# A change to a kernel

A Trainium2 kernel in raw Bass. Each change is traced through the code before it is run; then its result is given, and at the end why.

## The inputs

From the reference program:

~~~python
D_MODEL = 1024
BATCH = 1
SEQ = 128
DEPTH = 2
DEC_BATCH = 1
DEC_SEQ = 128
PAST_LEN = 128
GRID_W = 64
EPS = 1e-6
MIN_GATE = 1e-30
ROPE_BASE = 10000.0
Q_BLOCK = 128
H_DA = 8
DA_QK = 32
DA_V = 64
H_RET = 4
RET_DK = 64
RET_DV = 64
RET_CHUNK = 64
H_HG = 4
HG_DK = 64
HG_DV = 64
HG_CHUNK = 16
D_DA_QK = H_DA * 2 * DA_QK
D_DA_V = H_DA * DA_V
D_RET_QK = H_RET * RET_DK
D_RET_V = H_RET * RET_DV
D_HG_K = H_HG * HG_DK
D_HG_V = H_HG * HG_DV
IN_SPLITS = (D_DA_QK, D_DA_QK, D_DA_V,
             D_RET_QK, D_RET_QK, D_RET_V, D_RET_V,
             D_HG_K, D_HG_K, D_HG_K, D_HG_V, D_HG_V)
D_IN = 2 * D_DA_QK + D_DA_V + 2 * D_RET_QK + 2 * D_RET_V + 3 * D_HG_K + 2 * D_HG_V
D_MIX = D_DA_V + D_RET_V + D_HG_V
N_EXPERTS = 16
N_GROUPS = 4
EXPERTS_PER_GROUP = 4
TOP_K = 2
D_EXPERT = 512
MASKED_SCORE = -2.0
kernel_name = "hybrid_diffusion_prefix_step"
~~~

The reference program's inputs, by name, type and shape:

~~~text
x_prompt: float32 [1, 128, 1024]
x_sample: float32 [1, 128, 1024]
cache_k: float32 [1, 2, 128, 8, 2, 32]
cache_v: float32 [1, 2, 128, 8, 64]
state_ret: float32 [1, 2, 2, 4, 64, 64]
state_hgrn: float32 [1, 2, 2, 4, 64, 64]
c: float32 [1, 1024]
c_ctx: float32 [1024]
w_in: float32 [2, 1024, 3840]
w_out: float32 [2, 1024, 1024]
w_ada: float32 [2, 1024, 6144]
b_ada: float32 [2, 6144]
norm_mix: float32 [2, 1024]
norm_ffn: float32 [2, 1024]
da_qnorm: float32 [2, 32]
da_knorm: float32 [2, 32]
da_lambda: float32 [2, 4, 32]
da_subln: float32 [2, 64]
ret_decay: float32 [2, 2, 4]
ret_norm: float32 [2, 64]
hg_lb: float32 [2, 256]
hg_norm: float32 [2, 64]
w_router: float32 [1024, 16]
router_bias: float32 [16]
w_gate: float32 [2, 16, 1024, 512]
w_up: float32 [2, 16, 1024, 512]
w_down: float32 [2, 16, 512, 1024]
~~~

## The kernel

This version passes the check below. Parts that the changes do not touch are left out, as marked.

~~~python
import itertools
import math
from contextlib import ExitStack
import numpy as np
import concourse.bass as bass
from concourse import mybir
from concourse.alu_op_type import AluOpType as ALU
P = 128
D = 1024
KC = D // P
L = 2
NG = 2
D_IN = 3840
NH, DQ, DV = 8, 32, 64
HR, DR = 4, 64
# ... lines 16 to 22 left out
BLK = 512
# ... lines 24 to 32 left out
def host_constants():
# ... lines 34 to 49 left out
    at = [(32 * (2 * a + h), g) for h in range(2) for a in range(2) for g in range(NG)]
    c["pickm"] = np.stack([t == row + g for row, g in at], 1)
    at = [(32 * j, g) for j in range(4) for g in range(NG)]
# ... lines 53 to 63 left out
    c["lami"] = np.tile(np.array([[a, 1.0 - a] for a in li]).reshape(1, -1), (P, 1))
    return {k: np.ascontiguousarray(v, dtype=np.float32) for k, v in c.items()}
class Ledger:
# ... lines 67 to 69 left out
        self.count, self.found, self.where, self.turn = {}, {}, "start", 0
    def made(self, sem, label=None, n=1):
        key = (sem, self.where)
        self.count[key] = self.count.get(key, 0) + n
        if label is not None:
            self.found[(self.place(), *label)] = (sem, self.where, self.count[key])
        return self.where, self.count[key]
# ... lines 77 to 84 left out
        if where[0] in "TA":
# ... lines 86 to 92 left out
class Counts:
    def __init__(self, led, sem):
        self.led, self.sem, self.l, self.t = led, sem, 0, 0
        self.cum = {0: 0}
        self.last = None
# ... lines 98 to 106 left out
    def before(self, sem, l=None):
        return self.value(sem, f"L{self.l if l is None else l}", 0)
    def of(self, *label, l=None):
        return self.sem(self.find(label, l)[0])
    def at(self, *label, l=None):
        return self.value(*self.find(label, l))
    def makes(self, *label):
        self.last = (label[0], *self.led.made(label[0], label))
# ... lines 115 to 117 left out
    def claim(self, b):
        where, n = self.led.made(f"bank{b}_claim")
        t = self.led.totals
        for w in SECTIONS:
            t[(f"bank{b}_free", w)] = t.get((f"bank{b}_full", w), 0)
        return self.value(f"bank{b}_free", where, n - 1)
    def fills(self, b, *label):
        self.led.made(f"bank{b}_full", label)
        return self.sem(f"bank{b}_full")
    def freed(self, read, *label):
        sem, where, n = self.find(read)
# ... lines 129 to 131 left out
        self.last = (sem, where, n)
        return self.sem(sem)
    def bank(self, *read):
        return int(self.find(read)[0][4])
    def loads(self, s):
        where, n = self.led.made(f"slot{s}_turn")
# ... lines 138 to 141 left out
def build(nc, io, known, final=False):
# ... lines 143 to 145 left out
    led = Ledger(known)
    led.final = final
    ap = io["ap"]
    v = nc.vector
    with ExitStack() as ctx:
        sems = {}
        def S(name):
            if name not in sems:
                sems[name] = ctx.enter_context(nc.semaphore(name))
            return sems[name]
        def sb(name, *shape):
            return ctx.enter_context(nc.sbuf_tensor(name, [P, *shape], f32))
        ps = ctx.enter_context(nc.psum_tensor("ps", [P, 8, BLK], f32))
# ... lines 159 to 163 left out
        modX, modG = sb("modX", BLK), sb("modG", L, BLK)
        modTs = sb("modT", L, 4, KC, NG)
        C = {n: sb("c_" + n, a.shape[1]) for n, a in io["consts"].items()}
# ... lines 167 to 170 left out
        wqk, lamp = sb("wqk", 2, DQ), sb("lamp", 4, DQ)
        subln, rnorm, hnorm = sb("subln", DV), sb("rnorm", DR), sb("hnorm", DR)
        rdec, rdecH = sb("rdec", 2 * HR), sb("rdecH", 2, HR // 2)
# ... lines 174 to 176 left out
        lam, lams = sb("lam", 8), sb("lams", 2)
        decT, decin, decend = sb("decT", HR, P), sb("decin", 2, HR // 2, P), sb("decend", HR, 2)
        stat = sb("stat", NG, 64)
        sq, t1, nsq = sb("sq", D), sb("t1", D), sb("nsq", BLK)
# ... lines 181 to 184 left out
        e2 = sb("e2", 2, BLK)
# ... lines 186 to 204 left out
        seat, seatG, seatT = (pf[:, 4 * D + i * NG * P:4 * D + (i + 1) * NG * P].rearrange("p (g s) -> p g s", g=NG) for i in range(3))
        rows = xs[:].rearrange("p g (k q) -> p g k q", k=KC)
# ... lines 207 to 213 stand in the diff
            return a.rearrange("p h (n z b) -> p h n z b", z=2, b=1 << lv)[:, :, :, z]
# ... lines 215 to 219 left out
            return tots[:, base:base + HR * NG * n].rearrange("p (h g n) -> p h g n", h=HR, g=NG)
        def passes(g):
# ... lines 222 to 234 stand in the diff
        block = ctx.enter_context(nc.Block())
        def one(i):
            return slice(i, i + 1)
# ... lines 238 to 297 left out
        def _(pe):
# ... lines 299 to 301 left out
            def mm(*a, **k):
                ins = nc.tensor.matmul(*a, **k)
                return ins
# ... lines 305 to 321 left out
            def bank_of_transposes(label, sources, b=None):
# ... lines 323 to 325 left out
                pe.wait_ge(S(f"bank{b}_free"), c.claim(b))
# ... lines 327 to 330 left out
                last.then_inc(c.fills(b, *label), 1)
            def by_feature(stage, rows):
                transposed(stage, rows)
                copied(stage)
            def transposed(stage, rows):
                for g in range(NG):
                    pe.wait_ge(c.of(rows, g), c.at(rows, g))
                    xv = xs[:, g].rearrange("p (q k) -> p k q", k=KC)
                    for h in range(2):
                        bank_of_transposes((stage + "T", g, h), [xv[:, 4 * h + k, :] for k in range(4)])
            def copied(stage):
                for g in range(NG):
                    for h in range(2):
                        pe.wait_ge(c.of(stage + "S", g, h), c.at(stage + "S", g, h))
            for b in range(8):
                pe.sem_inc(c.makes(f"bank{b}_free"), 1)
            pe.wait_ge(c.of("silT"), c.at("silT"))
            ada_done = [0, 0]
            def ada_step(l, what, k):
                b = 1
                if k == 0:
                    pe.wait_ge(S(f"bank{b}_free"), c.claim(b))
# ... lines 353 to 359 left out
                if k == KC - 1:
                    last.then_inc(c.fills(b, "ada", l, what), 1)
# ... lines 362 to 366 left out
            for l in range(L):
                c.l = l
                led.where = f"L{l}"
                def modulation_by_feature(l, norm, b=0):
                    pe.wait_ge(c.of("modX", l, norm), c.at("modX", l, norm))
                    pe.wait_ge(S(f"bank{b}_free"), c.claim(b))
                    mv = modX[:].rearrange("p (q k) -> p k q", k=KC)
                    for k in range(KC):
                        for h in range(2):
                            last = mm(ps[64 * h:64 * h + 64, b, 4 * k:4 * k + 4], mv[:, k, :], C["pickm"][:, 4 * h:4 * h + 4], start=True, stop=True)
                            if k < KC - 1:
# ... lines 378 to 401 stand in the diff
                    for g in range(NG):
                        pe.wait_ge(c.of(f"hn1S{g}", 1), c.at(f"hn1S{g}", 1))
                turn_of_banks = itertools.cycle((2, 3, 0))
                def next_bank():
                    b = next(turn_of_banks)
                    pe.wait_ge(S(f"bank{b}_free"), c.claim(b))
                    return b
                def by_head(name, p, ss):
# ... lines 410 to 418 left out
                    last.then_inc(c.fills(b, "projP", name, p), 1)
                    if p:
                        owed.extend(ss)
                def by_head_pair(a, ss):
# ... lines 423 to 429 left out
                    last.then_inc(c.fills(b, "projP", "r", a), 1)
                    if a:
                        owed.extend(ss)
                def by_token(name, g, half, ss, b=None):
# ... lines 434 to 438 left out
                    if half:
                        last.then_inc(c.fills(b, "projP", name, g), 1)
# ... lines 441 to 443 left out
                def diagonal(g):
# ... lines 445 to 447 left out
                    pe.wait_ge(S(f"bank{b}_free"), c.claim(b))
                    for h in range(HR):
                        last = mm(ps[:, b, h * P:(h + 1) * P], X[:, h, tok(g)], Y[:, h, tok(g)], start=True, stop=True)
                    last.then_inc(c.fills(b, "hD", g), 1)
# ... lines 452 to 537 left out
                def ret_values(g):
# ... lines 539 to 549 left out
                    last.then_inc(c.fills(b, "ro", g), 1)
# ... lines 551 to 590 left out
                        level(0, 4)
                        level(1, 4)
# ... lines 593 to 599 stand in the diff
                by_token("v", 0, 1, ss, b)
                hg_values(0)
# ... lines 602 to 632 left out
                ret_values(0)
                ret_values(1)
# ... lines 635 to 643 stand in the diff
                    for g in range(NG):
                        b = 4 + 2 * (n % 2) + g
                        pe.wait_ge(S(f"bank{b}_free"), c.claim(b))
# ... lines 647 to 657 stand in the diff
                pe.wait_ge(c.of("picks", 0), c.at("picks", 0))
                pe.wait_ge(S("bank2_free"), c.claim(2))
                mm(ps[:, 2, 0:NG * NE], step_pattern(1, 1), rt[:, 13].rearrange("p g e -> p (g e)"), start=True, stop=True)
# ... lines 661 to 672 stand in the diff
                pe.wait_ge(S("rounds"), l + 2)
                c.cum[l + 1] = count_of_rounds(pe, l + 1)
                with pe.Fori(c.cum[l], c.cum[l + 1]) as r:
                    c.t = r
                    led.where = f"T{l}"
                    for t in range(TURNS):
                        led.turn = t
                        pe.wait_ge(c.of("seat", 0), c.at("seat", 0))
                        for half in range(2):
                            pe.wait_ge(S(f"bank{half}_free"), c.claim(half))
# ... lines 683 to 685 left out
                            last.then_inc(c.fills(half, "xT", half), 1)
                        for i in range(2):
                            pe.wait_ge(S(f"bank{2 + i}_free"), c.claim(2 + i))
                            for half in range(2):
                                pair = [slot(), slot()]
                                pe.wait_ge(c.of("xTs", half), c.at("xTs", half))
# ... lines 692 to 699 left out
                            last.then_inc(c.fills(2 + i, "gu", i), 1)
# ... lines 701 to 705 left out
                        for h in range(2):
                            pe.wait_ge(S(f"bank{2 + h}_free"), c.claim(2 + h))
                        for half in range(2):
                            pair = [slot(), slot()]
                            rows_of = [ring[:, s].rearrange("p k n -> p (k n)").rearrange("p (k n) -> p k n", k=KE // 2) for s in pair]
                            for h in range(2):
# ... lines 712 to 719 left out
                                if half:
                                    last.then_inc(c.fills(2 + h, "yP", h), 1)
# ... lines 722 to 724 left out
                        for h in range(2):
                            pe.wait_ge(c.of("ys", h), c.at("ys", h))
                            for g in range(NG):
# ... lines 728 to 736 stand in the diff
            c = Counts(led, S)
            led.where = "start"
            tt, ts, stt = v.tensor_tensor, v.tensor_scalar, v.scalar_tensor_tensor
            step = ["dve_step"]
            def st(ins, *label):
                ins.then_inc(c.makes(*(label or (step[0],))), 1)
                dve.wait_ge(S(c.last[0]), c.last_value())
            def red(out, in_, op=ALU.add):
                return v.tensor_reduce(out=out, in_=in_, axis=AX, op=op)
# ... lines 746 to 759 left out
            for l in range(L):
# ... lines 761 to 767 left out
                def modulation_by_feature(l, norm):
                    dve.wait_ge(c.of("modT", l, norm), c.at("modT", l, norm))
                    b = c.bank("modT", l, norm)
                    both = modTs[:, l, 2 * norm:2 * norm + 2]
                    tt(both.rearrange("p a k g -> p k a g"), ps[:, b, 0:2 * KC * NG].rearrange("p (k a g) -> p k a g", a=2, g=NG),
                       badaTs[:, l, 2 * norm:2 * norm + 2].rearrange("p a (k o) -> p k a o", o=1).broadcast_to([P, KC, 2, NG]), ALU.add).then_inc(c.freed(("modT", l, norm)), 1)
                    dve.wait_ge(S(c.last[0]), c.last_value())
                    st(stt(out=modTs[:, l, 2 * norm + 1], in0=modTs[:, l, 2 * norm + 1], scalar=1.0, in1=nrmTs[:, l, norm].rearrange("p (k o) -> p k o", o=1).broadcast_to([P, KC, NG]), op0=ALU.add, op1=ALU.mult), "modS", l, norm)
# ... lines 776 to 787 left out
                if l == 0:
# ... lines 789 to 809 left out
                    st(tt(lbt[:, 0], lbin[:, 0], lbin[:, 0], ALU.subtract))
                    st(tt(lbt[:, 1], bound, lbin[:, 0], ALU.subtract))
# ... lines 812 to 839 stand in the diff
                    E, R = e2[:, p], F[:, 2 * p:2 * p + 2, :].rearrange("p h t -> p (h t)")
                    dve.wait_ge(c.of("projP", "f", p), c.at("projP", "f", p))
                    b = c.bank("projP", "f", p)
                    ts(E, ps[:, b], -80.0, None, ALU.max).then_inc(c.freed(("projP", "f", p), "zc", p), 1)
# ... lines 844 to 847 left out
                    for hl in range(2):
                        h = 2 * p + hl
                        for d, to in enumerate((X, Y)):
                            q = slice(64 * d, 64 * d + 64)
                            lab = ("hk", p) if (hl and d) else ()
# ... lines 853 to 873 left out
                def evac_block(name):
                    dve.wait_ge(c.of("projP", name, 0), c.at("projP", name, 0))
                    b = c.bank("projP", name, 0)
                    v.tensor_copy(proj[:, 0, T_OF[name]:T_OF[name] + BLK], ps[:, b]).then_inc(c.freed(("projP", name, 0), "projS", name, 0), 1)
                    dve.wait_ge(S(c.last[0]), c.last_value())
                def diagonal(g):
# ... lines 880 to 882 left out
                    tt(A[:, g], ps[:, b].rearrange("p (h t) -> p h t", h=HR), C["ident"][:].rearrange("p (o t) -> p o t", o=1).broadcast_to([P, HR, P]), ALU.mult).then_inc(c.freed(("hD", g)), 1)
                    dve.wait_ge(S(c.last[0]), c.last_value())
                def level(g, lv):
# ... lines 886 to 892 left out
                    for r in range(2):
                        bank = 4 + 2 * g + r
                        at = (2 * lv + r) * 64
                        mask = C["masks"][:, at:at + 64].bitcast(mybir.dt.int32).rearrange("p (o n b) -> p o n b", o=1, b=b).broadcast_to([P, HR, 64 // b, b])
                        lab = ("hA", g, lv) if r else ()
# ... lines 898 to 903 left out
                    st(v.tensor_copy(F[64:128, :, tok(g)], second[64:128, :, tok(g)]), "hM", g)
                def queries_and_keys(g):
# ... lines 906 to 912 left out
                    for r in range(2):
                        lab = ("qkn", g) if (not g and r) else ()
# ... lines 915 to 924 left out
                def group_norm(read, n, w, g, at, base):
# ... lines 926 to 932 left out
                    tt(out, ps[:, b, 0:m].rearrange("p (h d) -> p h d", h=n), sums.rearrange("p (h o) -> p h o", o=1).broadcast_to([P, n, 64]), ALU.mult).then_inc(c.freed(read), 1)
# ... lines 934 to 944 left out
                def query_columns(g):
                    dve.wait_ge(c.of("daqT", g), c.at("daqT", g))
                    v.tensor_copy(qT[:, g], ps[:, c.bank("daqT", g)].rearrange("p (m t) -> p m t", m=4)).then_inc(c.freed(("daqT", g), "qT", g), 1)
# ... lines 948 to 957 left out
                def differences(g, p):
# ... lines 959 to 965 left out
                    for hd in range(n // 2):
# ... lines 967 to 969 left out
                        lab = ("wP", g, p) if hd == n // 2 - 1 else ()
                        st(stt(out=first, in0=second, scalar=inv[:, i0 + 1:i0 + 2], in1=first, op0=ALU.mult, op1=ALU.add), *lab)
                def ret_decayed(g):
                    for hl in range(2):
                        dve.wait_ge(c.of("rS", g, hl), c.at("rS", g, hl))
                        pick = lambda a: a.rearrange("p (hp hl) t -> p hl hp t", hl=2)[:, hl]
                        lab = ("rA", g) if hl else ()
                        tt(pick(rA[:, g]), ps[:, 4 + 2 * g + hl, 0:256].rearrange("p (h t) -> p h t", h=2), pick(decT[:]), ALU.mult).then_inc(c.freed(("rS", g, hl), *lab), 1)
                        dve.wait_ge(S(c.last[0]), c.last_value())
                gates(0)
# ... lines 980 to 987 stand in the diff
                for lv in range(NLV):
                    if lv == 4:
                        evac_block("b")
                    for g in range(NG):
# ... lines 992 to 998 stand in the diff
                gated_norm("ho", hnorm, 1, 28, 768, T_GG)
# ... lines 1000 to 1009 left out
                dve.wait_ge(c.of("decin"), c.at("decin"))
# ... lines 1011 to 1015 left out
                dve.wait_ge(c.of("decend"), c.at("decend"))
                tt(kd[:, 0].rearrange("p h (r d) -> p h r d", r=2), ps[:, c.bank("rkd"), 0:256].rearrange("p (h o d) -> p h o d", h=HR, o=1).broadcast_to([P, HR, 2, DR]), decend[:].rearrange("p h (r o) -> p h r o", o=1).broadcast_to([P, HR, 2, DR]), ALU.mult).then_inc(c.freed(("rkd",), "rkdS"), 1)
                dve.wait_ge(S(c.last[0]), c.last_value())
                ret_decayed(0)
                ret_decayed(1)
# ... lines 1021 to 1026 stand in the diff
                        dve.wait_ge(c.of("mixT", g, h), c.at("mixT", g, h))
                        b = c.bank("mixT", g, h)
                        v.tensor_copy(hnT[:, 4 * h:4 * h + 4, g * P:(g + 1) * P], ps[:, b].rearrange("p (k t) -> p k t", k=4)).then_inc(c.freed(("mixT", g, h), "mixS", g, h), 1)
                        dve.wait_ge(S(c.last[0]), c.last_value())
# ... lines 1031 to 1037 stand in the diff
                        lab = ("x1", g) if n == 3 else ()
# ... lines 1039 to 1046 stand in the diff
                st(ts(rt[:, 3], rt[:, 0], 1.0, None, ALU.add))
                st(v.reciprocal(sc, rt[:, 3]))
# ... lines 1049 to 1080 left out
                for g in range(NG):
                    for h in range(2):
                        if (2 * g + h) % 2:
                            dve.wait_ge(c.of("rows", g, h), c.at("rows", g, h))
                            b = c.bank("rows", g, h)
                            v.tensor_copy(xs[:, g, h * BLK:(h + 1) * BLK], ps[:, b]).then_inc(c.freed(("rows", g, h), "rowsS", g, h), 1)
# ... lines 1087 to 1096 left out
                for i in range(1, NG * P // SLOTS):
                    st(ts(need[:, i:i + 1], need[:, 0:1], float(i * SLOTS), None, ALU.is_gt))
# ... lines 1099 to 1106 stand in the diff
                    led.where = f"T{l}"
                    step[0] = "dve_turn"
# ... lines 1109 to 1131 left out
                    ts(seatno[:], seatno[:], -float(SLOTS), None, ALU.add).then_inc(S("later_seats"), 1)
                    dve.wait_ge(S("later_seats"), r + 1)
                step[0] = "dve_step"
                led.where = f"A{l}"
# ... lines 1136 to 1142 stand in the diff
                        lab = ("x2", g) if h else ()
                        st(tt(x[:, g, sl], x[:, g, sl], t1[:, 0:BLK], ALU.add), *lab)
        @block.scalar
        def _(acte):
            c = Counts(led, S)
            led.where = "start"
            def st(ins, *label):
                ins.then_inc(c.makes(*(label or (step[0],))), 1)
                acte.wait_ge(S(c.last[0]), c.last_value())
            act_ = nc.scalar.activation
            step = ["act_step"]
            def ex_(out, in_, scale=1.0, **k):
                return act_(out, in_, AF.Exp, scale=scale, **k)
# ... lines 1156 to 1159 left out
            def evac(read, out, *label, fn=None):
                acte.wait_ge(c.of(*read), c.at(*read))
                b = c.bank(*read)
                src = ps[:, b]
# ... lines 1164 to 1170 stand in the diff
            st(ex_(sile[:].rearrange("p g k -> p (g k)"), condT[:].rearrange("p g k -> p (g k)"), -1.0), "sile", 0)
            led.found[(led.where, "sile")] = led.found[(led.where, "sile", 0)]
            acte.wait_ge(c.of("begin_dma"), c.at("begin_dma"))
            for l in range(L):
# ... lines 1175 to 1177 left out
                def squares(stage):
                    for g in range(NG):
                        if stage == "xn1":
                            acte.wait_ge(S("x2"), c.before("x2"))
# ... lines 1182 to 1185 left out
                def store(dst, src):
                    acte.dma_start(dst, src).then_inc(S("stored"), 16)
                    led.made("stored", ("stored",), 16)
                squares("xn1")
                acte.wait_ge(S("stored"), c.before("stored"))
                def modulation(l, what, norm):
                    if l and not norm:
                        acte.wait_ge(c.of("modT", 0, 1), c.at("modT", 0, 1))
                    evac(("ada", l, what), modX[:], "modX", l, norm)
# ... lines 1195 to 1204 left out
                if l == 0:
# ... lines 1206 to 1213 left out
                    acte.wait_ge(c.of("lbd", L - 1), c.at("lbd", L - 1))
                    for l_ in range(L):
                        st(ex_(lbin[:, l_], lbt[:, l_]), "lbe", l_)
# ... lines 1217 to 1243 stand in the diff
                    for g in range(NG):
                        acte.wait_ge(c.of("projS", block_, g), c.at("projS", block_, g))
# ... lines 1246 to 1253 left out
                def exponentials(g, p):
# ... lines 1255 to 1257 left out
                    for j in range(4):
# ... lines 1259 to 1261 left out
                        lab = ("expd", g, p) if j == 3 else ()
                        ins.then_inc(c.freed(("score", g, p, j), *lab), 1)
# ... lines 1264 to 1274 left out
                for p in range(2):
                    acte.wait_ge(c.of("zc", p), c.at("zc", p))
                    st(ex_(e2[:, p], e2[:, p], -1.0), "ze", p)
                for p in range(2):
# ... lines 1279 to 1291 stand in the diff
                    rstd(g, slice(32, 64), DQ, ("qkr", g))
                squares_of(HR, 28, "ho", 0)
# ... lines 1294 to 1300 stand in the diff
                rstd(1, slice(32, 64), DQ, ("qkr", 1))
# ... lines 1302 to 1320 left out
                squares_of(HR, 24, "ro", 1)
# ... lines 1322 to 1338 stand in the diff
                shifted("hn2", 1)
                evac(("router",), None, "rexp", fn=lambda src: ex_(rt[:, 0].rearrange("p g e -> p (g e)"), src[:, 0:NG * NE], -1.0))
                acte.wait_ge(c.of("stored"), c.at("stored"))
# ... lines 1342 to 1345 left out
                with acte.Fori(c.cum[l], c.cum[l + 1]) as r:
# ... lines 1347 to 1349 left out
                    for t in range(TURNS):
# ... lines 1351 to 1354 left out
                        st(ex_(ge, ps[:, 2], -1.0), "gexp")
                        evac(("actT",), None, "actTs", fn=lambda src: nc.scalar.copy(actT, src.rearrange("p (k s) -> p k s", k=KE)))
# ... lines 1357 to 1365 stand in the diff
            acte.dma_start(ap["o_ys"][0], x[:, 1]).then_inc(S("stored"), 16)
            acte.wait_ge(S("stored"), c.value("stored", "end", 0) + 32)
        @block.gpsimd
        def _(pool):
# ... lines 1370 to 1387 left out
            for l in range(L):
                c.l = l
                led.where = f"L{l}"
                if l:
                    for g in range(NG):
                        pool.wait_ge(c.of("mixed", g, l=l - 1), c.at("mixed", g, l=l - 1))
# ... lines 1394 to 1407 left out
                for dst, src in loads:
                    pool.dma_start(dst, src).then_inc(S("params"), 16)
# ... lines 1410 to 1426 left out
                for lv in range(NLV):
                    b = 1 << lv
                    for g in range(NG):
                        for r in range(2):
                            pool.wait_ge(c.of("hS", g, lv, r), c.at("hS", g, lv, r))
# ... lines 1432 to 1437 stand in the diff
        "w_router", "router_bias", "w_gate", "w_up", "w_down"]
_OUTS = [("o_yp", (1, P, D)), ("o_ys", (1, P, D)), ("o_k", (1, L, P, NH, 2, DQ)), ("o_v", (1, L, P, NH, DV)),
         ("o_ret", (1, L, 2, HR, DR, DR)), ("o_hg", (1, L, 2, HR, DR, DR))]
def kernel(**inputs):
# ... lines 1442 to 1448 left out
    for nth in range(3):
        nc = bacc.Bacc("TRN2", target_bir_lowering=False, num_devices=1)
        dram = {n: nc.dram_tensor(n, a.shape, mybir.dt.from_np(a.dtype), kind="ExternalInput").ap() for n, a in arrays.items()}
# ... lines 1452 to 1457 stand in the diff
    return tuple(r.results[0]["out_" + n] for n, _ in _OUTS)
~~~

## The check

Each version is built for the chip and then run in the instruction-level simulator with its race detector on. The run must end, and the outputs must be finite and agree with the reference within bounds. A version can fail by a data race, a semaphore race, a deadlock, NaN or inf, wrong values, a read of memory that it has not written, or a refusal by the build. The simulator fills memory that was never written with NaN and refuses most reads of bytes that still belong to an earlier tile. The race detector takes semaphore waits and drains, with what follows from them, as order. Queue order serves between TensorE's matmuls and transposes, except in the row-tile case below; on another engine it does not order a compute instruction's write after an earlier compute instruction's read, whatever the distance. It also counts as data races, when nothing orders them, two engines on one PSUM bank and 32-partition quadrant, reads included; two matmuls from different row tiles of one tiling mode into one bank and quadrant; and two Pool instructions in which different Q7 cores both read or both write the same 16 partitions, the cores being counted from each operand's start partition. A wait on an engine's compute instruction covers its earlier compute instructions. Most reads of SBUF or PSUM bytes last written under another tensor's name are refused, padding included.

## Change 1, to the kernel above

~~~diff
--- before.py
+++ after.py
@@ -207,7 +207,8 @@
         gbuf1 = xy[:].rearrange("p a h t -> p a (h t)")
         gbuf2 = eP[:].rearrange("p a n -> p (a n)")[:, 0:NG * D].rearrange("p (g n) -> p g n", g=NG)
         swish_of = {"gg": sq[:, 0:BLK].rearrange("p (g n) -> p g n", g=NG), "rg": sq[:, BLK:D].rearrange("p (g n) -> p g n", g=NG)}
-        zero = e2[:, 0]
+        zero = e2[:, 0, 0:BLK // 2]
+        zeros = zero.bitcast(mybir.dt.bfloat16)
         def tok(g):
             return slice(g * P, (g + 1) * P)
         def half_blocks(a, lv, z):
@@ -222,13 +223,14 @@
             return (0,) if g == 0 else (0, 1)
         def eslot(g, p):
             return 0 if g == 0 else 1 - p
+        gates_out = ap["gates"]
         w_in = ap["w_in"].rearrange("l (p k) n -> p l k n", k=KC)
         w_ada = ap["w_ada"].rearrange("l (p k) (v n) -> p l k v n", k=KC, n=D)
         w_out = ap["w_out"].rearrange("l (p k) n -> p l k n", k=KC)
-        ADA = {"x": (0, 1), "y": (3, 4), "g": (2, 5)}
+        ADA = {"x": (0, 1), "g": (2, 5), "y": (3, 4)}
         EARLY = [(0, "x", k) for k in range(KC)]
-        LATER = [[(0, "y", k) for k in range(KC)] + [(0, "g", k) for k in range(KC)] + [(1, "x", k) for k in range(KC)],
-                 [(1, "y", k) for k in range(KC)] + [(1, "g", k) for k in range(KC)]]
+        LATER = [[(0, "g", k) for k in range(KC)] + [(0, "y", k) for k in range(KC)] + [(1, "x", k) for k in range(KC)],
+                 [(1, "g", k) for k in range(KC)] + [(1, "y", k) for k in range(KC)]]
         w_gate = ap["w_gate"].rearrange("l e (p k) f -> p (l e) k f", k=KC)
         w_up = ap["w_up"].rearrange("l e (p k) f -> p (l e) k f", k=KC)
         w_down = ap["w_down"].rearrange("l e (p k) d -> p (l e) k d", k=KE)
@@ -378,24 +380,15 @@
                                 pay(last)
                     last.then_inc(c.fills(b, "modT", l, norm), 1)
                 if l == 0:
-                    for step in EARLY[0:2]:
+                    for step in EARLY[0:5]:
                         ada_step(*step)
                     pe.wait_ge(c.of("begin_dma"), c.at("begin_dma"))
                     transposed("hn1", "xn1")
-                    for step in EARLY[2:]:
+                    for step in EARLY[5:]:
                         ada_step(*step)
                     modulation_by_feature(0, 0)
                 else:
                     transposed("hn1", "xn1")
-                def spread_gate(a):
-                    for g in range(NG):
-                        for h in range(2):
-                            b = 2 * g + h
-                            pe.wait_ge(S(f"bank{b}_free"), c.claim(b))
-                            j = NG * (2 * a + h) + g
-                            last = mm(ps[:, b, :], C["pickg"][:, j:j + 1].broadcast_to([P, P]), modG[:, l, :], start=True, stop=True)
-                            last.then_inc(c.fills(b, "gateP", a, g, h), 1)
-                pe.wait_ge(c.of("later_dma"), c.at("later_dma"))
                 if l:
                     copied("hn1")
                 else:
@@ -593,7 +586,7 @@
                 ada_behind("b")
                 level(0, 6)
                 level(1, 6)
-                modulation_by_feature(l, 1, next(turn_of_banks))
+                pe.wait_ge(c.of("later_dma"), c.at("later_dma"))
                 pe.wait_ge(c.of("params"), c.at("params"))
                 ss = open_block("v")
                 b = by_token("v", 0, 0, ss)
@@ -635,9 +628,8 @@
                 da_weights(1, 1)
                 end_state(0, "r", T_RV)
                 ada_steps(len(LATER[l]))
-                pe.wait_ge(c.of("bias"), c.at("bias"))
+                modulation_by_feature(l, 1, next(turn_of_banks))
                 da_values(1, 1)
-                spread_gate(0)
                 by_feature("mix", "mixed")
                 for n in range(4):
                     ss = [slot(), slot()]
@@ -647,11 +639,18 @@
                         last = sweep(ps[:, b, 0:256], lambda k: hnT[:, k, g * P:(g + 1) * P], lambda k: ring[:, ss[k // KH], k % KH, 0:256], KC)
                         last.then_inc(c.fills(b, "out", n, g), 1)
                     owed.extend(ss)
-                by_feature("hn2", "xn2")
+                transposed("hn2", "xn2")
+                pe.wait_ge(c.of("zeroed"), c.at("zeroed"))
+                for b in range(4, 8):
+                    pe.wait_ge(S(f"bank{b}_free"), c.claim(b))
+                    mm(ps[:, b, :], zeros[:, 0:P], zeros[:, 0:BLK], start=True, stop=False, skip_group_check=True)
+                copied("hn2")
                 pe.wait_ge(S(f"bank{2}_free"), c.claim(2))
                 for g in range(NG):
                     last = sweep(ps[:, 2, g * NE:(g + 1) * NE], lambda k: hnT[:, k, g * P:(g + 1) * P], lambda k: wrt[:, k, :], KC)
                 last.then_inc(c.fills(2, "router"), 1)
+                if l + 1 < L:
+                    modulation_by_feature(l + 1, 0)
                 for g in range(NG):
                     for h in range(2):
                         bank_of_transposes(("rows", g, h), [hnT[:, 4 * h + k, g * P:(g + 1) * P] for k in range(4)])
@@ -661,12 +660,6 @@
                 for d in range(2):
                     last = mm(ps[:, 2, NG * NE:2 * NG * NE], step_pattern(d, 0), rt[:, 13].rearrange("p g e -> p (g e)"), start=(d == 0), stop=(d == 1))
                 last.then_inc(c.fills(2, "ahead"), 1)
-                if l + 1 < L:
-                    modulation_by_feature(l + 1, 0)
-                pe.wait_ge(c.of("zeroed"), c.at("zeroed"))
-                for b in range(4, 8):
-                    pe.wait_ge(S(f"bank{b}_free"), c.claim(b))
-                    mm(ps[:, b, :], zero[:, 0:P], zero[:, 0:BLK], start=True, stop=False, skip_group_check=True)
                 for g in range(NG):
                     for h in range(2):
                         pe.wait_ge(c.of("rowsS", g, h), c.at("rowsS", g, h))
@@ -728,9 +721,8 @@
                                 pay(mm(ps[:, 4 + 2 * g + h, :], seatT[:, g, :], ys[:, h, :], start=False, stop=False, skip_group_check=True))
                 led.where = f"A{l}"
                 for b in range(4, 8):
-                    last = mm(ps[:, b, :], zero[:, 0:P], zero[:, 0:BLK], start=False, stop=True, skip_group_check=True)
+                    last = mm(ps[:, b, :], zeros[:, 0:P], zeros[:, 0:BLK], start=False, stop=True, skip_group_check=True)
                     last.then_inc(c.fills(b, "y", b - 4), 1)
-                spread_gate(1)
             assert not owed
         @block.vector
         def _(dve):
@@ -812,28 +804,30 @@
                     st(ts(oml[:].rearrange("p l h -> p (l h)"), lbt[:].rearrange("p l h -> p (l h)"), -1.0, 1.0, ALU.mult, ALU.add))
                 else:
                     shifted("hn1", 0)
-                dve.wait_ge(c.of("params"), c.at("params"))
-                dve.wait_ge(c.of("later_dma"), c.at("later_dma"))
-                st(v.tensor_copy(lams[:], C["lami"][:, l * 2:l * 2 + 2]))
-                st(tt(t1[:, 0:32], lamp[:, 0], lamp[:, 1], ALU.mult))
-                st(tt(t1[:, 32:64], lamp[:, 2], lamp[:, 3], ALU.mult))
-                st(red(lam[:, 0:2], t1[:, 0:64].rearrange("p (a b) -> p a b", a=2)), "lamsum", 0)
-                dve.wait_ge(c.of("lamexp"), c.at("lamexp"))
-                st(tt(lam[:, 4:5], lam[:, 2:3], lam[:, 3:4], ALU.subtract))
-                st(tt(lam[:, 5:6], lam[:, 4:5], lams[:, 0:1], ALU.add))
-                st(ts(lam[:, 6:7], lam[:, 5:6], -1.0, None, ALU.mult))
-                st(ts(subln[:], subln[:], lams[:, 1:2], None, ALU.mult))
-                dve.wait_ge(c.of("rdec"), c.at("rdec"))
-                st(ts(rdec[:], rdec[:], -1.0, None, ALU.mult))
-                for hl in range(2):
-                    q = slice(64 * hl, 64 * hl + 64)
-                    st(v.tensor_copy(rdecH[q], rdec[q].rearrange("p (r hp hl) -> p hl r hp", r=2, hl=2)[:, hl]), "rdecn", hl)
-                led.found[(led.where, "rdecn", 0)] = led.found[(led.where, "rdecn", 1)]
-                dve.wait_ge(c.of("decT"), c.at("decT"))
-                tb = t1[:, 0:BLK].rearrange("p (h t) -> p h t", h=HR)
-                for d, half in enumerate((decT[:], tb)):
-                    st(tt(half, half, C["tri"][:, d * P:(d + 1) * P].rearrange("p (o t) -> p o t", o=1).broadcast_to([P, HR, P]), ALU.mult))
-                st(tt(decT[:], decT[:], tb, ALU.add), "decS", 0)
+                def layer_constants():
+                    dve.wait_ge(c.of("params"), c.at("params"))
+                    dve.wait_ge(c.of("later_dma"), c.at("later_dma"))
+                    st(v.tensor_copy(lams[:], C["lami"][:, l * 2:l * 2 + 2]))
+                    st(tt(t1[:, 0:32], lamp[:, 0], lamp[:, 1], ALU.mult))
+                    st(tt(t1[:, 32:64], lamp[:, 2], lamp[:, 3], ALU.mult))
+                    st(red(lam[:, 0:2], t1[:, 0:64].rearrange("p (a b) -> p a b", a=2)), "lamsum", 0)
+                    dve.wait_ge(c.of("lamexp"), c.at("lamexp"))
+                    st(tt(lam[:, 4:5], lam[:, 2:3], lam[:, 3:4], ALU.subtract))
+                    st(tt(lam[:, 5:6], lam[:, 4:5], lams[:, 0:1], ALU.add))
+                    st(ts(lam[:, 6:7], lam[:, 5:6], -1.0, None, ALU.mult))
+                    st(ts(subln[:], subln[:], lams[:, 1:2], None, ALU.mult))
+                    dve.wait_ge(c.of("rdec"), c.at("rdec"))
+                    st(ts(rdec[:], rdec[:], -1.0, None, ALU.mult))
+                    for hl in range(2):
+                        q = slice(64 * hl, 64 * hl + 64)
+                        st(v.tensor_copy(rdecH[q], rdec[q].rearrange("p (r hp hl) -> p hl r hp", r=2, hl=2)[:, hl]), "rdecn", hl)
+                    led.found[(led.where, "rdecn", 0)] = led.found[(led.where, "rdecn", 1)]
+                def retention_decays():
+                    dve.wait_ge(c.of("decT"), c.at("decT"))
+                    tb = t1[:, 0:BLK].rearrange("p (h t) -> p h t", h=HR)
+                    for d, half in enumerate((decT[:], tb)):
+                        st(tt(half, half, C["tri"][:, d * P:(d + 1) * P].rearrange("p (o t) -> p o t", o=1).broadcast_to([P, HR, P]), ALU.mult))
+                    st(tt(decT[:], decT[:], tb, ALU.add), "decS", 0)
                 dhd = lambda a: a.rearrange("p (h t) -> p h t", h=2)
                 lb, one_less = lbt[:, l], oml[:, l]
                 def gates(p):
@@ -980,8 +974,10 @@
                 gates(1)
                 queries(0)
                 queries(1)
+                layer_constants()
                 evac_block("i")
                 swish("gg", T_GG)
+                retention_decays()
                 diagonal(0)
                 diagonal(1)
                 evac_block("a")
@@ -992,7 +988,8 @@
                         level(g, lv)
                 merged(0)
                 merged(1)
-                modulation_by_feature(l, 1)
+                st(v.memset(zero, 0.0), "zeroed", 0)
+                led.found[(led.where, "zeroed")] = led.found[(led.where, "zeroed", 0)]
                 queries_and_keys(0)
                 evac_block("v")
                 gated_norm("ho", hnorm, 0, 28, 768, T_GG)
@@ -1021,6 +1018,7 @@
                 differences(1, 1)
                 gated_norm("ro", rnorm, 0, 24, 512, T_RG, "mixed", 0)
                 gated_norm("ro", rnorm, 1, 24, 512, T_RG)
+                modulation_by_feature(l, 1)
                 da_norm(1, 1, "mixed", 1)
                 for g in range(1):
                     for h in range(2):
@@ -1031,7 +1029,7 @@
                 for n in range(4):
                     for g in range(NG):
                         sl = slice(n * 256, (n + 1) * 256)
-                        dve.wait_ge(c.of("gateS", 0, g, n // 2), c.at("gateS", 0, g, n // 2))
+                        dve.wait_ge(c.of("gate1"), c.at("gate1"))
                         dve.wait_ge(c.of("out", n, g), c.at("out", n, g))
                         tt(t1[:, 0:256], ps[:, 4 + 2 * (n % 2) + g, 0:256], gbuf1[:, g, sl], ALU.mult).then_inc(c.freed(("out", n, g)), 1)
                         dve.wait_ge(S(c.last[0]), c.last_value())
@@ -1039,8 +1037,8 @@
                         st(tt(x[:, g, sl], x[:, g, sl], t1[:, 0:256], ALU.add), *lab)
                 normed("xn2")
                 shifted("hn2", 1)
-                st(v.memset(zero[:], 0.0), "zeroed", 0)
-                led.found[(led.where, "zeroed")] = led.found[(led.where, "zeroed", 0)]
+                if l + 1 < L:
+                    modulation_by_feature(l + 1, 0)
                 G4 = lambda a: a.rearrange("p g (q e) -> p g q e", e=4)
                 dve.wait_ge(c.of("rexp"), c.at("rexp"))
                 sc, sel = rt[:, 1], rt[:, 2]
@@ -1099,8 +1097,6 @@
                 st(red(need[:, 4:5], need[:, 1:NG * P // SLOTS]))
                 st(stt(out=roundsf[:, one(l + 1)], in0=need[:, 4:5], scalar=1.0, in1=roundsf[:, one(l)], op0=ALU.add, op1=ALU.add))
                 st(v.tensor_copy(roundsi[:, one(l + 1)], roundsf[:, one(l + 1)]), "rounds")
-                if l + 1 < L:
-                    modulation_by_feature(l + 1, 0)
                 c.cum[l + 1] = count_of_rounds(dve, l + 1)
                 with dve.Fori(c.cum[l], c.cum[l + 1]) as r:
                     c.t = r
@@ -1136,7 +1132,7 @@
                 for g in range(NG):
                     for h in range(2):
                         sl = slice(h * BLK, (h + 1) * BLK)
-                        dve.wait_ge(c.of("gateS", 1, g, h), c.at("gateS", 1, g, h))
+                        dve.wait_ge(c.of("gate2"), c.at("gate2"))
                         dve.wait_ge(c.of("y", 2 * g + h), c.at("y", 2 * g + h))
                         tt(t1[:, 0:BLK], ps[:, 4 + 2 * g + h], gbuf2[:, g, sl], ALU.mult).then_inc(c.freed(("y", 2 * g + h)), 1)
                         dve.wait_ge(S(c.last[0]), c.last_value())
@@ -1164,7 +1160,7 @@
                 (nc.scalar.copy(out, src) if fn is None else fn(src)).then_inc(c.freed(read, *label), 1)
                 acte.wait_ge(S(c.last[0]), c.last_value())
             nc.scalar.preload_act_table_set("natural_log_exp_and_others")
-            for name in ("stored", "bias", "mixed", "x2"):
+            for name in ("stored", "mixed", "x2"):
                 acte.sem_inc(c.makes(name), 1)
             acte.wait_ge(c.of("cond_dma"), c.at("cond_dma"))
             acte.wait_ge(c.of("eps"), c.at("eps"))
@@ -1217,27 +1213,28 @@
                     led.found[(led.where, "lbe")] = led.found[(led.where, "lbe", L - 1)]
                 else:
                     shifted("hn1", 0)
-                acte.wait_ge(c.of("params"), c.at("params"))
-                acte.wait_ge(c.of("later_dma"), c.at("later_dma"))
-                acte.wait_ge(c.of("lamsum", 0), c.at("lamsum", 0))
-                st(ex_(lam[:, 2:4], lam[:, 0:2]), "lamexp", 0)
-                led.found[(led.where, "lamexp")] = led.found[(led.where, "lamexp", 0)]
-                st(ex_(rdec[:], rdec[:]), "rdec", 0)
-                led.found[(led.where, "rdec")] = led.found[(led.where, "rdec", 0)]
-                acte.wait_ge(c.of("rdecn", 0), c.at("rdecn", 0))
-                acte.wait_ge(S("x2"), c.before("x2"))
-                for d in range(2):
-                    for h in range(HR):
-                        lab = ("decT", 0) if (d and h == HR - 1) else ()
-                        st(ex_(t1[:, h * P:(h + 1) * P] if d else decT[:, h], C["dist"][:, d * P:(d + 1) * P], rdec[:, d * HR + h:d * HR + h + 1]), *lab)
-                led.found[(led.where, "decT")] = led.found[(led.where, "decT", 0)]
-                for d in range(2):
-                    for hp in range(2):
-                        st(ex_(decin[:, d, hp], C["inpos"][:, d * P:(d + 1) * P], rdecH[:, d, hp:hp + 1]), "decin", 2 * d + hp)
-                led.found[(led.where, "decin")] = led.found[(led.where, "decin", 3)]
-                for d in range(2):
-                    st(ex_(decend[:, :, d], rdec[:, d * HR:(d + 1) * HR], C["endpos"][:, d:d + 1]), "decend", d)
-                led.found[(led.where, "decend")] = led.found[(led.where, "decend", 1)]
+                def layer_constants():
+                    acte.wait_ge(c.of("params"), c.at("params"))
+                    acte.wait_ge(c.of("later_dma"), c.at("later_dma"))
+                    acte.wait_ge(c.of("lamsum", 0), c.at("lamsum", 0))
+                    st(ex_(lam[:, 2:4], lam[:, 0:2]), "lamexp", 0)
+                    led.found[(led.where, "lamexp")] = led.found[(led.where, "lamexp", 0)]
+                    st(ex_(rdec[:], rdec[:]), "rdec", 0)
+                    led.found[(led.where, "rdec")] = led.found[(led.where, "rdec", 0)]
+                    acte.wait_ge(c.of("rdecn", 0), c.at("rdecn", 0))
+                    acte.wait_ge(S("x2"), c.before("x2"))
+                    for d in range(2):
+                        for h in range(HR):
+                            lab = ("decT", 0) if (d and h == HR - 1) else ()
+                            st(ex_(t1[:, h * P:(h + 1) * P] if d else decT[:, h], C["dist"][:, d * P:(d + 1) * P], rdec[:, d * HR + h:d * HR + h + 1]), *lab)
+                    led.found[(led.where, "decT")] = led.found[(led.where, "decT", 0)]
+                    for d in range(2):
+                        for hp in range(2):
+                            st(ex_(decin[:, d, hp], C["inpos"][:, d * P:(d + 1) * P], rdecH[:, d, hp:hp + 1]), "decin", 2 * d + hp)
+                    led.found[(led.where, "decin")] = led.found[(led.where, "decin", 3)]
+                    for d in range(2):
+                        st(ex_(decend[:, :, d], rdec[:, d * HR:(d + 1) * HR], C["endpos"][:, d:d + 1]), "decend", d)
+                    led.found[(led.where, "decend")] = led.found[(led.where, "decend", 1)]
                 def evac_block(name):
                     evac(("projP", name, 1), proj[:, 1, T_OF[name]:T_OF[name] + BLK], "projS", name, 1)
                 def swish(name, block_, col):
@@ -1279,13 +1276,14 @@
                     acte.wait_ge(c.of("projP", "q", p), c.at("projP", "q", p))
                     acte.wait_ge(c.of("hk", p), c.at("hk", p))
                     st(ex_(e2[:, p], ps[:, c.bank("projP", "q", p)], -1.0), "qe", p)
+                layer_constants()
                 evac_block("i")
                 swish("gg", "i", T_GG)
                 if l == 0:
-                    modulation(l, "y", 1)
+                    evac(("ada", l, "g"), modG[:, l], "modG")
                 evac_block("a")
                 if l:
-                    modulation(l, "y", 1)
+                    evac(("ada", l, "g"), modG[:, l], "modG")
                 evac_block("b")
                 for g in range(1):
                     acte.wait_ge(c.of("qkm", g), c.at("qkm", g))
@@ -1294,7 +1292,7 @@
                 evac_block("v")
                 squares_of(HR, 28, "ho", 1)
                 if l == 0:
-                    evac(("ada", l, "g"), modG[:, l], "modG")
+                    modulation(l, "y", 1)
                 evac(("hkd",), kd[:, 1].rearrange("p h n -> p (h n)"), "hkdS")
                 evac(("dakT", 0), kTs[:].rearrange("p m t -> p (m t)"), "kT", 0)
                 acte.wait_ge(c.of("qkm", 1), c.at("qkm", 1))
@@ -1322,17 +1320,10 @@
                 weights(1, 1)
                 end_state(0, "r", "o_ret")
                 if l:
-                    evac(("ada", l, "g"), modG[:, l], "modG")
-                for a in range(2):
-                    for h in range(2):
-                        acte.dma_start(modG[32 * (2 * a + h) + NG:32 * (2 * a + h) + NG + 1, l], ap["b_ada"][one(l), (2 + 3 * a) * D + h * BLK:(2 + 3 * a) * D + (h + 1) * BLK]).then_inc(S("bias"), 16)
-                led.made("bias", ("bias",), 64)
-                if l + 1 < L:
+                    modulation(l, "y", 1)
+                else:
                     modulation(l + 1, "x", 0)
                 squares_of(4, 20, "dao", 1, 1)
-                for g in range(NG):
-                    for h in range(2):
-                        evac(("gateP", 0, g, h), gbuf1[:, g, h * BLK:(h + 1) * BLK], "gateS", 0, g, h)
                 for h in range(2):
                     evac(("mixT", 1, h), None, "mixS", 1, h, fn=lambda src: nc.scalar.copy(hnT[:, 4 * h:4 * h + 4, P:2 * P], src.rearrange("p (k t) -> p k t", k=4)))
                 squares("xn2")
@@ -1357,9 +1348,6 @@
                         evac(("yP", 0), ys[:, 0], "ys", 0)
                 step[0] = "act_step"
                 led.where = f"A{l}"
-                for g in range(NG):
-                    for h in range(2):
-                        evac(("gateP", 1, g, h), gbuf2[:, g, h * BLK:(h + 1) * BLK], "gateS", 1, g, h)
             led.where = "end"
             acte.wait_ge(S("x2"), 1 + NG * L)
             acte.dma_start(ap["o_yp"][0], x[:, 0]).then_inc(S("stored"), 16)
@@ -1432,6 +1420,30 @@
                         keep = half_blocks(Y[:, :, tok(g)], lv, 1)
                         other = block_products(lv)[:, :, g].rearrange("p h (n z o) -> p h n z o", z=2, o=1)[:, :, :, 0]
                         put(g_.tensor_tensor(keep, keep, other.broadcast_to([P, HR, P // (2 * b), b]), ALU.mult), "hY", g, lv + 1)
+                pool.wait_ge(c.of("modG"), c.at("modG"))
+                for a in range(2):
+                    for h in range(2):
+                        row = 32 * (2 * a + h)
+                        pool.dma_start(modG[row:row + NG, l], ap["b_ada"][one(l), (2 + 3 * a) * D + h * BLK:(2 + 3 * a) * D + (h + 1) * BLK].broadcast_to([NG, BLK]), accum_op=ALU.add).then_inc(S("bias"), 16)
+                led.made("bias", ("bias",), 64)
+                pool.wait_ge(c.of("bias"), c.at("bias"))
+                for a in range(2):
+                    for h in range(2):
+                        row = 32 * (2 * a + h)
+                        pool.dma_start(gates_out[l, a, :, h * BLK:(h + 1) * BLK], modG[row:row + NG, l]).then_inc(S("gates_out"), 16)
+                led.made("gates_out", ("gates_out",), 64)
+                pool.wait_ge(c.of("gates_out"), c.at("gates_out"))
+                for a, (buf, name) in enumerate(((gbuf1, "gate1"), (gbuf2, "gate2"))):
+                    if a == 0:
+                        for g in range(NG):
+                            pool.wait_ge(c.of("hM", g), c.at("hM", g))
+                            pool.wait_ge(c.of("ho", g), c.at("ho", g))
+                    else:
+                        for g in range(NG):
+                            pool.wait_ge(c.of("dao", g, g), c.at("dao", g, g))
+                    for g in range(NG):
+                        pool.dma_start(buf[:, g, :], gates_out[l, a, g:g + 1].broadcast_to([P, D])).then_inc(S(name), 16)
+                    led.made(name, (name,), 16 * NG)
     return dict(led.count), dict(led.found)
 _INS = ["x_prompt", "x_sample", "cache_k", "cache_v", "state_ret", "state_hgrn", "c", "c_ctx", "w_in", "w_out", "w_ada", "b_ada",
         "norm_mix", "norm_ffn", "da_qnorm", "da_knorm", "da_lambda", "da_subln", "ret_decay", "ret_norm", "hg_lb", "hg_norm",
@@ -1452,6 +1464,7 @@
         outs = {n: nc.dram_tensor("out_" + n, shape, mybir.dt.float32, kind="ExternalOutput").ap() for n, shape in _OUTS}
         aps = {n: dram["in_" + n] for n in _INS}
         aps.update(outs)
+        aps["gates"] = nc.dram_tensor("gates", (L, 2, NG, D), mybir.dt.float32, kind="Internal").ap()
         io = {"ap": aps, "consts": consts, "cap": {n: dram["const_" + n] for n in consts}}
         known = build(nc, io, known, nth == 2)
     r = run_bass_kernel_spmd(nc, [arrays], core_ids=[0])
~~~

### Trace

1. Hunks in order.
- `zero` shrinks to `e2[:, 0, 0:256]`, and `zeros` is its bf16 view.
- `gates_out` is added and the ADA order becomes g, y, x.
- PE runs five early steps before its `begin_dma` wait. `spread_gate` goes. The `later_dma` wait moves behind level 6.
- PE `modulation_by_feature(l, 1)` moves behind all ada steps. Zeroing of banks 4-7 moves between `transposed("hn2")` and `copied("hn2")`. `modulation_by_feature(l + 1, 0)` moves before the rows transposes.
- DVE and ACT `layer_constants` move behind the queries. `retention_decays` splits off.
- The memset of `zero` moves behind `merged`. DVE modulations move.
- DVE gate waits become `gate1` and `gate2`.
- ACT drops its bias DMAs and gate evacuations.
- Pool adds bias by accumulating DMA, stores to DRAM `gates`, and broadcasts into `gbuf1` and `gbuf2`.

2. Are the `zeros` operands legal and written? 256 fp32 make 512 bf16, so `zeros[:, 0:BLK]` spans exactly the memset bytes, under the name `e2`. Both matmul operands are bf16 and the output is an fp32 bank of 512 columns. `start=True` sets the bits of every column on all four quadrants, so later `start=False` products add. The values hold.

3. Can the earlier memset hit live data in `e2`? ACT writes `e2[:, p]` at `"ze"` and `"qe"`, and DVE reads it in `gates` and `queries`, all before `merged`. The bodies that could use `e2` between `merged` and the old memset place are partly left out. Layer 1 rewrites `e2` only after DVE waited on `("y", 2 * g + h)`, which PE's last zero matmuls fill. The printed lines show no conflict.

4. Does the ada reorder still hand bank 1 round? Layer 0: PE fills g, y, (1,x), and ACT evacuates g after `swish("gg")`, y after `squares_of(HR, 28, "ho", 1)`, x after `end_state(0, "r")`. Layer 1: g after `evac_block("a")`, y after `end_state`. Both orders match the `LATER` lists.

5. Is there a cycle through `modX`? ACT's `modulation(1, "x", 0)` waits on `modT` (0,1). PE fills it after `ada_steps(len(LATER[l]))`, whose last group needs only y's release, already given by ACT. PE then needs `modX` (0,1), given at the same point. DVE frees that `modT` bank after the `ro` norms and before `da_norm(1, 1)`. The order is consistent, and no cycle appears.

6. Five early steps: bank 1 stays claimed from k=0 to k=7, while the hn1 transposes run after k=4 instead of k=1. Bank 1 was held at that point before too, so the bank set used is unaffected. EARLY[5:] supplies the remaining three steps, eight in total.

7. Zeroing now holds banks 4-7 while `("rows", g, h)` is transposed. Would a rows transpose claim one of those banks? The bank choice for `b=None` is left out. A choice within 4-7 would block there; the visible lines do not decide it. Router uses bank 2 and modulation uses bank 0, both outside the held set. Each zero claim waits on `bank{b}_free`, released by the DVE products for n=2 and n=3.

8. Does the delayed `retention_decays` expose `t1`? DVE reads `t1[:, 0:64]` in `red` before `rdecn`, and ACT waits on `rdecn` before writing `t1[:, 0:512]`. In between, DVE now runs `evac_block("i")` (into `proj`) and `swish("gg")`. `swish_of["gg"]` lies in `sq`; the rest of the swish body is left out. DVE then waits on `decT` before it reads. `decin` and `decend` keep their waits at the later consumers.

9. The removed early waits for `params` and `later_dma`: DVE and ACT now take them inside `layer_constants`, before `C["ident"]`, `tri`, `dist` and masks are read. `pickm` was already used ahead of the old wait. PE's levels multiply X and Y; its own wait comes before the `v` block. This order covers the visible constant reads.

10. Pool DMA on `modG`: `pool.wait_ge(c.of("modG"), ...)` follows ACT's evacuation. Rows 0-1, 32-33, 64-65 and 96-97 are disjoint across the four accumulates. The Trainium skill's DMA page puts accumulate during DMA on GpSimd only, and this one is issued there. `bias` rises by 64 per layer: 64, then 128 at layer 1, since its initial increment is gone. The wait takes the full total, so partial counts cannot satisfy it.

11. DRAM: four stores write `gates[l, a, :, half]`, `gates_out` reaches 64 or 128, then the broadcast reads `[1, D]` to `[P, D]`. The same page says only a completion wait orders DMAs, and that wait is there. Every byte read was stored. `gate1` and `gate2` reach 32 and 64, and DVE waits for full totals.

12. Who still uses `gbuf1`'s bytes? X and Y are read by DVE up to `hM` and by PE before `ho`; Pool waits on both for both g. Whether PE reads `xy` after `ho` lies in left-out lines. Pool's own `hY` work precedes, and the wait on DVE's `hM` covers its last products. Layer 1's writes to `xy` come after DVE consumed `gate1`.

13. `gbuf2` overlays `eP`. The last weights read are (0,0), (1,0), (1,1); PE fills `dao` (1,1) last, and Pool waits for (0,0) and (1,1). A wait covers PE's earlier instructions. DVE consumes the buffer in A, before `x2`, and ACT waits on `x2` in the next layer. Use of `eP` inside the turns is not printed.

14. Pool in layer 1 now waits on semaphores that grow in the turns, such as bank 1's release for `modG`. Whether its `Counts` has `cum[1]` lies in left-out lines, as does the lookup of `gate2` from section A. These remain the open places on bookkeeping.

15. Weighing: no certain fault follows from the printed lines. The riskiest new accesses are Pool's broadcasts over `xy` and `eP`, closed by the waits on `("hM", g)`, `("ho", g)` and `("dao", g, g)`. What stays open is a race on those buffers or a failure in the counting of turns. The forecast is a pass, held with moderate confidence.

Verdict before the run: it passes the check (chance of passing: 60 in 100).

### Result

The version passed the check.

## Why change 1 passed

A near version was refused by the build:

~~~text
ValueError: Cannot broadcast partition dimension for SBTensorHandle or PSumTensorHandle
  line 1463, in kernel: known = build(nc, io, known, nth == 2)
  line 1355, in build: @block.gpsimd
  line 1440, in _: pool.dma_start(buf[:, g, h * BLK:(h + 1) * BLK], modG[row:row + 1, l].broadcast_to([P, BLK])).then_inc(S(name), 16)
~~~

From that version to this one:

~~~diff
--- before.py
+++ after.py
@@ -224,4 +224,5 @@
         def eslot(g, p):
             return 0 if g == 0 else 1 - p
+        gates_out = ap["gates"]
         w_in = ap["w_in"].rearrange("l (p k) n -> p l k n", k=KC)
         w_ada = ap["w_ada"].rearrange("l (p k) (v n) -> p l k v n", k=KC, n=D)
@@ -1160,5 +1161,5 @@
                 acte.wait_ge(S(c.last[0]), c.last_value())
             nc.scalar.preload_act_table_set("natural_log_exp_and_others")
-            for name in ("stored", "bias", "mixed", "x2"):
+            for name in ("stored", "mixed", "x2"):
                 acte.sem_inc(c.makes(name), 1)
             acte.wait_ge(c.of("cond_dma"), c.at("cond_dma"))
@@ -1427,4 +1428,10 @@
                 led.made("bias", ("bias",), 64)
                 pool.wait_ge(c.of("bias"), c.at("bias"))
+                for a in range(2):
+                    for h in range(2):
+                        row = 32 * (2 * a + h)
+                        pool.dma_start(gates_out[l, a, :, h * BLK:(h + 1) * BLK], modG[row:row + NG, l]).then_inc(S("gates_out"), 16)
+                led.made("gates_out", ("gates_out",), 64)
+                pool.wait_ge(c.of("gates_out"), c.at("gates_out"))
                 for a, (buf, name) in enumerate(((gbuf1, "gate1"), (gbuf2, "gate2"))):
                     if a == 0:
@@ -1436,8 +1443,6 @@
                             pool.wait_ge(c.of("dao", g, g), c.at("dao", g, g))
                     for g in range(NG):
-                        for h in range(2):
-                            row = 32 * (2 * a + h) + g
-                            pool.dma_start(buf[:, g, h * BLK:(h + 1) * BLK], modG[row:row + 1, l].broadcast_to([P, BLK])).then_inc(S(name), 16)
-                    led.made(name, (name,), 64)
+                        pool.dma_start(buf[:, g, :], gates_out[l, a, g:g + 1].broadcast_to([P, D])).then_inc(S(name), 16)
+                    led.made(name, (name,), 16 * NG)
     return dict(led.count), dict(led.found)
 _INS = ["x_prompt", "x_sample", "cache_k", "cache_v", "state_ret", "state_hgrn", "c", "c_ctx", "w_in", "w_out", "w_ada", "b_ada",
@@ -1460,4 +1465,5 @@
         aps = {n: dram["in_" + n] for n in _INS}
         aps.update(outs)
+        aps["gates"] = nc.dram_tensor("gates", (L, 2, NG, D), mybir.dt.float32, kind="Internal").ap()
         io = {"ap": aps, "consts": consts, "cap": {n: dram["const_" + n] for n in consts}}
         known = build(nc, io, known, nth == 2)
~~~

The easiest place to break was spreading one gate row over 128 partitions. The near version took that row from SBUF, with `modG[row:row + 1, l].broadcast_to([P, BLK])` as a DMA source. The build refused it: "Cannot broadcast partition dimension for SBTensorHandle or PSumTensorHandle". That rule comes from the message.

The passing version stores the biased rows to the DRAM tensor `aps["gates"]`. It broadcasts from there with `gates_out[l, a, g:g + 1].broadcast_to([P, D])`. This handle is neither SBUF nor PSUM.

The detour adds a DRAM write followed by a read. The Trainium skill's DMA page says only the completion semaphore orders such a pair. Four stores add 64 to `gates_out`, and `pool.wait_ge(c.of("gates_out"), c.at("gates_out"))` stands before the broadcasts. The wait on `bias` likewise separates the accumulating DMAs from the stores.

The broadcasts overwrite `xy` and `eP`. Waits on `("hM", g)`, `("ho", g)` and `("dao", g, g)` stand before them. DVE reads the gates only after two DMAs of 16 each per gate and layer: 32, then 64.

Only the SBUF broadcast was run as a failing variant. Dropping any of these waits is not run.

On a chip. No chip run of this version is shown, and a pass in the simulator leaves that open.

The trace in hindsight. The forecast was right. Step 11 decided it: all stored bytes, then a full completion wait, then the broadcast. It wrote "`[1, D]` to `[P, D]`" without asking whether a partition broadcast is legal for that memory, which is the rule the near version broke.

Step 1 is false in "the ADA order becomes g, y, x": the `ADA` dictionary becomes x, g, y. `LATER[0]` runs g, y, x and `LATER[1]` runs g, y.

The pass settles, for the simulator, the doubts left in steps 7, 12, 13 and 14: rows banks, later reads of `xy`, `eP` in the turns, and Pool's counts. Those steps, and parts of 3, 8 and 9, rested on left-out lines.

To carry over. When a change spreads one row over many partitions by DMA, check which memory the broadcast source is in, since the builder refuses an SBUF or PSUM partition broadcast. If the row goes through DRAM, check for a full completion wait between the store and the read.
